# A change to a kernel

A Trainium2 kernel in Tile. Each change is traced through the code before it is run; then its result is given, and at the end why.

## The inputs

From the reference program:

~~~python
D_MODEL = 1024
BATCH = 1
SEQ = 2048
DEPTH = 1
HG_HEADS = 8
HG_DK = 128
HG_DV = D_MODEL // HG_HEADS
HG_CHUNK = 64
RET_HEADS = 8
RET_DV = D_MODEL // RET_HEADS
RET_DK = RET_DV // 2
RET_CHUNK = 128
ROPE_BASE = 10000.0
EPS = 1e-6
HG_Q = HG_HEADS * HG_DK
HG_V = HG_HEADS * HG_DV
RET_Q = RET_HEADS * RET_DK
RET_V = RET_HEADS * RET_DV
SPLITS = [HG_Q, HG_Q, HG_V, HG_V, RET_Q, RET_Q, RET_V, RET_V, D_MODEL, D_MODEL]
D_IN = sum(SPLITS)
kernel_name = "hybrid_hgrn2_retention_gated_block"
_drawn_inputs = setup_inputs
def setup_inputs(seed: int = 0) -> dict:
    key = jax.random.key(seed)
    ks = jax.random.split(key, 12)
    f32 = jnp.float32
    x = jax.random.normal(ks[0], (BATCH, SEQ, D_MODEL), f32)
    c = jax.random.normal(ks[1], (BATCH, D_MODEL), f32)
    norm_g = 1.0 + 0.05 * jax.random.normal(ks[2], (DEPTH, D_MODEL), f32)
    w_ada = 0.5 * D_MODEL ** -0.5 * jax.random.normal(ks[3], (DEPTH, D_MODEL, 3 * D_MODEL), f32)
    b_ada = 0.02 * jax.random.normal(ks[4], (DEPTH, 3 * D_MODEL), f32)
    w_in = D_MODEL ** -0.5 * jax.random.normal(ks[5], (DEPTH, D_MODEL, D_IN), f32)
    hg_lb_logits = 0.5 * jax.random.normal(ks[6], (DEPTH + 1, HG_Q), f32)
    hg_norm_g = 1.0 + 0.05 * jax.random.normal(ks[7], (DEPTH, HG_V), f32)
    ret_norm_g = 1.0 + 0.05 * jax.random.normal(ks[8], (DEPTH, RET_V), f32)
    w_out = D_MODEL ** -0.5 * jax.random.normal(ks[9], (DEPTH, D_MODEL, D_MODEL), f32)
    final_g = 1.0 + 0.05 * jax.random.normal(ks[10], (D_MODEL,), f32)
    return {"x": x, "c": c, "norm_g": norm_g, "w_ada": w_ada, "b_ada": b_ada,
            "w_in": w_in, "hg_lb_logits": hg_lb_logits, "hg_norm_g": hg_norm_g,
            "ret_norm_g": ret_norm_g, "w_out": w_out, "final_g": final_g}
def setup_inputs(seed=0):
    import zlib
    import numpy as np
    out = dict(_drawn_inputs(seed))
    spreads = {}
    factors = {'norm_g': 4.096, 'b_ada': 3.833, 'hg_lb_logits': 8.0, 'hg_norm_g': 8.0, 'ret_norm_g': 8.0}
    for name, (base, spread) in spreads.items():
        noise = np.random.default_rng([zlib.crc32(name.encode()), seed]).standard_normal(out[name].shape)
        drawn = base * np.exp(spread * noise) if base else spread * noise
        out[name] = __import__('jax').numpy.asarray(drawn.astype(out[name].dtype))
    for name, factor in factors.items():
        out[name] = (out[name] * factor).astype(out[name].dtype)
    return out
~~~

## The kernel

This version passes the check below. Parts that the changes do not touch are left out, as marked.

~~~python
from contextlib import ExitStack, contextmanager
from itertools import chain
import concourse.bass as bass
import concourse.tile as tile
from concourse import mybir
from concourse.masks import make_identity
from concourse._compat import with_exitstack
F32 = mybir.dt.float32
F32R = mybir.dt.float32r
I32 = mybir.dt.int32
U8 = mybir.dt.uint8
AF = mybir.ActivationFunctionType
ALU = mybir.AluOpType
AX = mybir.AxisListType
PSUM = bass.MemoryType.PSUM
DRAM = bass.MemoryType.DRAM
EPS = 1e-6
D = 1024
L = 2048
P = 128
KT = D // P
H = 8
NP = H // 2
SB = 1024
NSB = L // SB
BLK = 512
NBLK = SB // BLK
CH = SB // P
NQP = 4
NV = 8
NRAW = 2
RING = 9
NGA = 6
GAP = 9.0
NPD = 3
@with_exitstack
def tile_hybrid(ctx: ExitStack, tc: tile.TileContext, a: dict, out: bass.AP):
    nc = tc.nc
    V, S, G = nc.vector, nc.scalar, nc.gpsimd
    class InOrder:
        def __init__(self):
            self.on = False
        def matmul(self, **kw):
            made = nc.tensor.matmul(**kw)
            return tc.keep_in_program_order(made) if self.on else made
        def transpose(self, **kw):
            made = nc.tensor.transpose(**kw)
            return tc.keep_in_program_order(made) if self.on else made
    PE = InOrder()
    cpool = ctx.enter_context(tc.tile_pool(name="cpool", bufs=1))
    hpool = ctx.enter_context(tc.tile_pool(name="hpool", bufs=1))
    wpool = ctx.enter_context(tc.tile_pool(name="wpool", bufs=1))
    upool = ctx.enter_context(tc.tile_pool(name="upool", bufs=1))
    dpool = ctx.enter_context(tc.tile_pool(name="dpool", bufs=1, space=DRAM))
    pp = ctx.enter_context(tc.tile_pool(name="pp", bufs=1, space=PSUM))
    def dense_ps(name):
        return pp.tile([P, 512], F32, name=name, tag="pd", bufs=NPD)
    small = {"o": 2, "lv": 1}
    def small_ps(name, tag):
        return pp.tile([P, 512], F32, name=name, tag=tag, bufs=small[tag])
    def const(name, shape, src, dt=F32):
        t = cpool.tile(shape, dt, name=name, tag=name)
        nc.sync.dma_start(out=t, in_=src)
        return t
    lates = []
    def const_(name, shape, src, dt=F32):
        t = cpool.tile(shape, dt, name=name, tag=name)
        lates.append((t, src))
        return t
    def late_consts():
        m32 = upool.tile([P, 512], I32, name="m32", tag="sg", bufs=3)
        nc.sync.dma_start(out=m32[:, 0:66], in_=a["msk"])
        G.tensor_copy(
            out=msk, in_=m32[:, 0:64].rearrange("p (l t) -> p l t", l=4).unsqueeze(2).broadcast_to([P, 4, 16, 16])
        )
        G.tensor_copy(out=dmsk, in_=m32[:, 64:66].unsqueeze(1).broadcast_to([P, 16, 2]))
        for t, src in lates:
            nc.sync.dma_start(out=t, in_=src)
    ident = cpool.tile([P, P], F32, name="ident", tag="ident")
    make_identity(nc, ident)
    mhalf = cpool.tile([P, 1], F32, name="mhalf", tag="mhalf")
    V.memset(mhalf, -0.5)
    ones = cpool.tile([P, P], F32, name="ones", tag="ones")
    V.memset(ones, 1.0)
    cT = const("cT", [P, KT], a["c_t"])
    lg = const("lg", [P, 2 * H], a["lb_t"])
    def rstd_of(dst, ss, width, n, eps=None):
        if eps is None:
            G.tensor_scalar(out=ss, in0=ss, scalar1=1.0 / n, scalar2=EPS, op0=ALU.mult, op1=ALU.add)
        else:
            V.scalar_tensor_tensor(out=ss, in0=ss, scalar=1.0 / n, in1=eps, op0=ALU.mult, op1=ALU.add)
        G.tensor_tensor(out=dst, in0=ss, in1=mhalf.broadcast_to([P, width]), op=ALU.pow)
    lbt = cpool.tile([P, 4 * H], F32, name="lbt", tag="lbt")
    lb = cpool.tile([P, H], F32, name="lb", tag="lb")
    omlb = cpool.tile([P, H], F32, name="omlb", tag="omlb")
    V.tensor_tensor(out=lbt[:, 0:H], in0=lg[:, 0:H], in1=lg[:, H : 2 * H], op=ALU.max)
    V.tensor_tensor(out=lbt[:, H : 2 * H], in0=lg[:, 0:H], in1=lbt[:, 0:H], op=ALU.subtract)
    V.tensor_tensor(out=lbt[:, 2 * H : 3 * H], in0=lg[:, H : 2 * H], in1=lbt[:, 0:H], op=ALU.subtract)
    S.activation(out=lbt[:, H : 3 * H], in_=lbt[:, H : 3 * H], func=AF.Exp)
    V.tensor_tensor(out=lbt[:, 3 * H : 4 * H], in0=lbt[:, H : 2 * H], in1=lbt[:, 2 * H : 3 * H], op=ALU.add)
    V.reciprocal(lbt[:, 3 * H : 4 * H], lbt[:, 3 * H : 4 * H])
    V.tensor_tensor(out=lb, in0=lbt[:, H : 2 * H], in1=lbt[:, 3 * H : 4 * H], op=ALU.mult)
    V.tensor_scalar(out=omlb, in0=lb, scalar1=-1.0, scalar2=1.0, op0=ALU.mult, op1=ALU.add)
    sc = cpool.tile([P, KT], F32, name="sc", tag="sc")
    S.activation(out=sc, in_=cT, func=AF.Sigmoid)
    V.tensor_tensor(out=sc, in0=sc, in1=cT, op=ALU.mult)
    ng = const("ng", [P, KT], a["ng_t"])
    bad = const("bad", [P, 2 * KT], a["bada_t"])
    V.tensor_scalar(out=bad[:, KT : 2 * KT], in0=bad[:, KT : 2 * KT], scalar1=1.0, scalar2=None, op0=ALU.add)
    modp, amul = {}, {}
    was = {}
    def ada_load(kt):
        for i in range(2):
            was[kt, i] = hpool.tile([P, D], F32, name=f"wa{kt}_{i}", tag="h1", bufs=8)
            nc.sync.dma_start(out=was[kt, i], in_=a["w_ada"][kt, i])
    def ada_row_of_c():
        scb = hpool.tile([P, D], F32, name="scb", tag="h1", bufs=8)
        dgs = upool.tile([P, 2049], F32, name="dgs", tag="k", bufs=1)
        for i in range(2):
            dg = dgs[:, i * 512 : (i + 1) * 512]
            for k4 in range(4):
                kt = 4 * i + k4
                V.tensor_scalar(
                    out=dg[:, k4 * P : (k4 + 1) * P], in0=ident, scalar1=sc[:, kt : kt + 1], scalar2=None, op0=ALU.mult
                )
            ps = dense_ps(f"scp{i}")
            PE.matmul(out=ps, lhsT=ones, rhs=dg, start=True, stop=True)
            V.tensor_copy(out=scb[:, i * 512 : (i + 1) * 512], in_=ps)
        return scb
    def ada(kt, scb):
        m = cpool.tile([P, 2], F32, name=f"modp{kt}", tag=f"modp{kt}")
        for i in range(2):
            w = was[kt, i]
            V.tensor_tensor_reduce(
                out=w, in0=w, in1=scb, scale=1.0, scalar=bad[:, i * KT + kt : i * KT + kt + 1], op0=ALU.mult, op1=ALU.add,
                accum_out=m[:, i : i + 1],
            )
        V.tensor_tensor(out=m[:, 1:2], in0=m[:, 1:2], in1=ng[:, kt : kt + 1], op=ALU.mult)
        modp[kt], amul[kt] = m[:, 0:1], m[:, 1:2]
    def ada_row(j):
        acc = upool.tile([P, 512], F32, name=f"acc{j}", tag="qk", bufs=2)
        bg_ = upool.tile([P, 512], F32, name=f"gate{j}", tag="tr", bufs=3)
        nc.sync.dma_start(out=bg_, in_=a["bgate"][:, j * 512 : (j + 1) * 512].broadcast_to([P, 512]))
        for k2 in range(KT // 2):
            w = wpool.tile([P, 2, 512], F32, name=f"wg{j}_{k2}", tag="raw", bufs=NRAW)
            nc.sync.dma_start(out=w, in_=a["w_gate"][j, 2 * k2 : 2 * k2 + 2].rearrange("k p n -> p k n"))
            for i in range(2):
                kt = 2 * k2 + i
                if kt == 0:
                    V.tensor_scalar(out=acc, in0=w[:, i, :], scalar1=sc[:, 0:1], scalar2=None, op0=ALU.mult)
                else:
                    V.scalar_tensor_tensor(
                        out=acc, in0=w[:, i, :], scalar=sc[:, kt : kt + 1], in1=acc, op0=ALU.mult, op1=ALU.add
                    )
            yield
        for _ in range(3):
            yield
        ps = small_ps(f"gps{j}", "lv")
        PE.matmul(out=ps, lhsT=ones, rhs=acc, start=True, stop=True)
        V.tensor_tensor(out=bg_, in0=ps, in1=bg_, op=ALU.add)
        gate[j] = bg_
    gate = {}
    msk = cpool.tile([P, 4, 16, 16], U8, name="msk", tag="msk")
    dmsk = cpool.tile([P, 16, 2], U8, name="dmsk", tag="dmsk")
# ... lines 165 to 167 left out
    af = cpool.tile([P, 16, P], F32, name="af", tag="af")
    G.memset(af, 0.0)
    ad = cpool.tile([P, 16, 32], F32, name="ad", tag="ad")
    G.memset(ad, 0.0)
    state = [cpool.tile([P, P], F32, name=f"st{h}", tag=f"st{h}") for h in range(H)]
    rstate = [cpool.tile([P, P], F32, name=f"rs{p}", tag=f"rs{p}") for p in range(NP)]
    mT_dram = dpool.tile([H, P, L], F32, name="mT_dram", tag="mT_dram")
    class Background:
        def __init__(self):
            self.lanes = []
            self.side = []
            self.late = []
            self.since = 0.0
            self.beat = 0.0
            self.bursts = 0
            self.now = 0.0
            self.posts = []
            self.hold = None
        def burst(self):
            if self.hold is None:
                return self.one_burst()
            with tc.issue_after(self.hold):
                return self.one_burst()
# ... lines 191 to 208 left out
        def merges(self):
            for m in list(self.late):
                if m():
                    self.late.remove(m)
        def post(self, wait, fn):
            self.posts.append((self.now + wait, fn))
        def deliver(self, all_=False):
            for x in list(self.posts):
                if all_ or x[0] <= self.now:
                    self.posts.remove(x)
                    x[1]()
        def aside(self):
            done = False
            for g in list(self.side):
                try:
                    done = not next(g) or done
                except StopIteration:
                    self.side.remove(g)
                    done = True
            return done
        def tick(self, w):
            self.since += w
            self.beat += w
            self.now += w
            self.deliver()
            if self.beat >= 4.0:
                self.beat = 0.0
                self.aside()
            if self.since >= GAP:
                if self.burst():
                    self.since = 0.0
        def force(self):
            self.since = 0.0
            posted = len(self.posts) > 0
            self.deliver(True)
            return self.burst() | self.aside() | posted
        def drain(self):
            while self.force():
                pass
    bg = Background()
    held = {}
    def take(tag, cap):
        while held.get(tag, 0) >= cap:
            if not bg.force():
                raise RuntimeError(f"no {tag} is freed")
        held[tag] = held.get(tag, 0) + 1
    def give(tag, n=1):
        held[tag] -= n
    hts = {}
    def load_x(t, nm):
        halves = []
        for i in range(2):
            xt = upool.tile([P, 512], F32, name=f"{nm}{t}_{i}", tag="v", bufs=NV)
            nc.sync.dma_start(out=xt, in_=a["x"][t * P : (t + 1) * P, i * 512 : (i + 1) * 512])
            halves.append(xt)
        return halves
    def load_x2(t, nm, xt):
        nc.sync.dma_start(out=xt, in_=a["x"][t * P : (t + 1) * P, :])
        return [xt[:, 0:512], xt[:, 512:1024]]
    def x_rstd(t, xt, nm):
        sq = upool.tile([P, 512], F32, name=f"sq{nm}", tag="sg", bufs=3)
        ss = upool.tile([P, 2], F32, name=f"xss{nm}", tag="ss", bufs=4)
        for i in range(2):
            S.activation(out=sq, in_=xt[i], func=AF.Square, accum_out=ss[:, i : i + 1])
        r = upool.tile([P, 2], F32, name=f"xr{nm}", tag="rr", bufs=4)
        V.tensor_tensor(out=r[:, 0:1], in0=ss[:, 0:1], in1=ss[:, 1:2], op=ALU.add)
        rstd_of(r[:, 0:1], r[:, 0:1], 1, D)
        return r[:, 0:1]
    def pair_h(nm, i):
        t = hpool.tile([P, 2, 512], F32R, name=nm, tag=f"h{i}", bufs=8)
        return t[:, 0, :], t[:, 1, :]
    def split_h(b, kt, pre):
        hi, lo = pair_h(f"h{b}_{kt}", b % 2)
        h32 = upool.tile([P, 512], F32, name=f"h32_{b}_{kt}", tag="sg", bufs=3)
        S.activation(out=h32, in_=pre, func=AF.Identity, scale=amul[kt], bias=modp[kt])
        if b != 1:
            S.activation(out=hi, in_=h32, func=AF.Copy)
        else:
            V.tensor_copy(out=hi, in_=h32)
        last = V.tensor_tensor(out=lo, in0=h32, in1=hi, op=ALU.subtract)
        hts[b, kt] = (hi, lo)
        return last
    def first_x(t, xt, r):
        for i in range(2):
            if t < 4:
                last = S.activation(out=xt[i], in_=xt[i], func=AF.Copy, scale=r)
            else:
                last = V.tensor_scalar(out=xt[i], in0=xt[i], scalar1=r, scalar2=None, op0=ALU.mult)
        return last
    def first_tr(b, xr, kts):
        pss = []
        for kt in kts:
            ps = small_ps(f"xps{b}_{kt}", ("o", "lv")[kt % 2])
            for t in range(4):
                PE.transpose(
                    out=ps[:, t * P : (t + 1) * P], in_=xr[t][kt // 4][:, (kt % 4) * P : (kt % 4 + 1) * P], identity=ident
                )
            pss.append(ps)
        return pss
    rbs = {}
    def block_r(b):
        rb = upool.tile([P, 512], F32, name=f"rb{b}", tag="qk", bufs=2)
        for t in range(4):
            xt = []
            for i in range(2):
                xt.append(upool.tile([P, 512], F32, name=f"xt{b}_{t}_{i}", tag="tr", bufs=3))
                nc.sync.dma_start(out=xt[i], in_=a["x"][(4 * b + t) * P : (4 * b + t + 1) * P, i * 512 : (i + 1) * 512])
            yield
            r = x_rstd(t, xt, f"b{b}_{t}")
            dg = upool.tile([P, P], F32, name=f"dgr{b}_{t}", tag="dgr", bufs=1)
            G.tensor_scalar(out=dg, in0=ident, scalar1=r, scalar2=None, op0=ALU.mult)
            yield
            yield
            yield
            ps = small_ps(f"rb{b}_{t}", "lv")
            PE.matmul(out=ps[:, 0:P], lhsT=ones, rhs=dg, start=True, stop=True)
            S.activation(out=rb[:, t * P : (t + 1) * P], in_=ps[:, 0:P], func=AF.Copy)
        rbs[b] = rb
    def block_h(b):
        xs = {}
        def load(kt):
            take("v", NV)
            xs[kt] = upool.tile([P, 512], F32, name=f"xT{b}_{kt}", tag="v", bufs=NV)
            nc.sync.dma_start(out=xs[kt], in_=a["x_t"][kt, :, b * BLK : (b + 1) * BLK])
        load(0)
        load(1)
        for kt in range(KT):
            while b not in rbs:
                yield True
            x = xs[kt]
            V.tensor_tensor(out=x, in0=x, in1=rbs[b], op=ALU.mult)
            give("v")
            split_h(b, kt, x)
            if kt + 2 < KT:
                load(kt + 2)
            yield
    wseq = []
    for sb in range(NSB):
# ... lines 347 to 354 left out
    class Ring:
        def __init__(self):
            self.pairs = [(g, k2) for g in range(len(wseq)) for k2 in range(KT // 2)]
            self.raws = {}
            self.tiles = {}
            self.nraw = 0
            self.nsplit = 0
            self.nfree = 0
            self.ahead = NRAW
            self.lasts = []
        def load(self, upto):
            while self.nraw < min(upto, len(self.pairs)):
                g, k2 = self.pairs[self.nraw]
                key, src = wseq[g]
                w = wpool.tile([P, 2, 512], F32, name=f"w{key[0]}{g}_{k2}", tag="raw", bufs=NRAW)
                if key[0] == "b":
                    for j in range(2):
                        nc.sync.dma_start(out=w[:, :, j * 256 : (j + 1) * 256], in_=src[j, k2])
                else:
                    nc.sync.dma_start(out=w, in_=src[k2])
                self.raws[self.nraw] = w
                self.nraw += 1
        def pump(self, limit=RING):
            while self.nsplit < min(self.nfree + limit, KT * len(wseq)):
                i = self.nsplit
                key = wseq[i // KT][0]
                self.load(i // 2 + 1)
                w = self.raws[i // 2][:, i % 2, :]
                hi = wpool.tile([P, 512], F32R, name=f"wh{key[0]}{i}", tag="whi", bufs=RING)
                lo = wpool.tile([P, 512], F32R, name=f"wl{key[0]}{i}", tag="wlo", bufs=RING)
                S.activation(out=hi, in_=w, func=AF.Copy)
                self.lasts.append(V.tensor_tensor(out=lo, in0=w, in1=hi, op=ALU.subtract).ins)
                self.tiles[key, i % KT] = (hi, lo)
                self.nsplit += 1
                self.load(self.nsplit // 2 + self.ahead)
        def release(self):
            self.nfree += 1
            self.pump()
    ring = Ring()
    def mm3(ps, lh, rh, first, last):
        PE.matmul(out=ps, lhsT=lh[0], rhs=rh[0], start=first, stop=False)
        PE.matmul(out=ps, lhsT=lh[0], rhs=rh[1], start=False, stop=False)
        return PE.matmul(out=ps, lhsT=lh[1], rhs=rh[0], start=False, stop=last)
    def group_tok(sb, key, c, nm):
        ps = dense_ps(f"{nm}_{sb * CH + c}")
        for kt in range(KT):
            tok_step(sb, key, c, ps, kt)
        return ps
    def group_two(sb, key, c, nm):
        pss = [dense_ps(f"{nm}_{sb * CH + c + i}") for i in range(2)]
        for kt in range(KT):
            for i in range(2):
                tok_step(sb, key, c + i, pss[i], kt)
        return pss
    def group_toks(sb, key, nm, c0=0, hook=None):
        for c in range(c0, CH - 2):
            yield c, group_tok(sb, key, c, nm)
        if hook:
            hook()
        yield from zip((CH - 2, CH - 1), group_two(sb, key, CH - 2, nm))
    def tok_step(sb, key, c, ps, kt):
        hh = hts[sb * NBLK + c // 4, kt]
        t = c % 4
        mm3(
            ps, (hh[0][:, t * P : (t + 1) * P], hh[1][:, t * P : (t + 1) * P]), ring.tiles[key, kt], kt == 0, kt == KT - 1
        )
        if c == CH - 1:
            ring.release()
        bg.tick(1.0)
    def group_ch(b, key, j, nm, last=False):
        ps = dense_ps(nm)
        for kt in range(KT):
# ... lines 427 to 440 left out
    NU = 2 * NBLK
    def unit_f(h, b, i, psf, f, k):
        sg = upool.tile([P, 512], F32, name=f"sgf{h}_{b}", tag="sg", bufs=3)
        S.activation(out=sg, in_=psf, func=AF.Sigmoid)
        if i == 0:
            V.memset(f[:, :, 512:513], 1.0)
        V.tensor_scalar(
            out=f[:, i, 0:512], in0=sg, scalar1=omlb[:, h : h + 1], scalar2=lb[:, h : h + 1], op0=ALU.mult, op1=ALU.add
        )
        V.tensor_scalar(
            out=k[:, i * 512 : (i + 1) * 512], in0=f[:, i, 0:512], scalar1=-1.0, scalar2=1.0, op0=ALU.mult, op1=ALU.add
        )
    def unit_q(h, b, i, psq, q):
        sg = upool.tile([P, 512], F32, name=f"sgq{h}_{b}", tag="sg", bufs=3)
        S.activation(out=sg, in_=psq, func=AF.Sigmoid)
        V.tensor_tensor(out=q[:, i * 512 : (i + 1) * 512], in0=psq, in1=sg, op=ALU.mult)
    def tree(p, sb, f, k, q):
        nm = f"{p}_{sb}"
        NC = 4 * NU
        f0 = upool.tile([P, NU], F32, name=f"f0{nm}", tag="f0", bufs=2)
        V.tensor_copy(out=f0, in_=f[:, :, 0])
# ... lines 462 to 464 left out
        qk0 = upool.tile([P, 32 * NU], F32, name=f"qk0{nm}", tag="qk0", bufs=1)
        V.tensor_tensor(out=qk0, in0=q16[:, :, 0], in1=k16[:, :, 0], op=ALU.mult)
# ... lines 467 to 473 left out
            ps = small_ps(f"lv{nm}_{m}", "lv")
# ... lines 475 to 539 left out
        tl = upool.tile([P, NC], F32, name=f"tl{nm}", tag="tl", bufs=2)
        V.tensor_copy(out=tl.rearrange("p (j c) -> p j c", j=NU), in_=f[:, :, 0:4])
# ... lines 542 to 544 left out
        for bb in range(NBLK):
            V.transpose(out=ff[:, bb * 1024 : (bb + 1) * 1024], in_=kk[:, bb * 1024 : (bb + 1) * 1024])
            dk = dpool.tile([P, 1024], F32, name=f"dk{nm}_{bb}", tag="dk", bufs=2 * NBLK)
            def fetch(bb=bb, dk=dk):
                for j in range(4):
                    nc.sync.dma_start(
                        out=placed[32 * j : 32 * j + 32, 8 * bb : 8 * bb + 8, :].rearrange("r c (i t) -> r c i t", i=4),
                        in_=dk.rearrange("(i r) (c j t) -> j r c i t", i=4, c=8, j=4)[j],
                    )
                age[bb] = bg.now
            def store(bb=bb, dk=dk, fetch=fetch):
                nc.sync.dma_start(out=dk, in_=ff[:, bb * 1024 : (bb + 1) * 1024])
                if bb == NBLK - 1:
                    give("f")
                bg.post(4.0, fetch)
# ... lines 560 to 565 left out
    def normed(pos, v, off, nm, gn, eps=None):
        ss = upool.tile([P, 2], F32, name=f"ss{nm}", tag="ss", bufs=4)
        rr = upool.tile([P, 2], F32, name=f"rr{nm}", tag="rr", bufs=4)
        junk = upool.tile([P, P], F32, name=f"jk{nm}", tag="jk", bufs=1)
        for i in range(2):
            S.activation(out=junk, in_=pos[i], func=AF.Square, accum_out=ss[:, i : i + 1])
        rstd_of(rr, ss, 2, P, eps)
        for i in range(2):
            V.scalar_tensor_tensor(
                out=v[:, off + i * P : off + (i + 1) * P], in0=pos[i], scalar=rr[:, i : i + 1],
                in1=gn[:, i * P : (i + 1) * P], op0=ALU.mult, op1=ALU.mult,
            )
    def hgrn_out(p, b0, vs, gn):
        scaled = set()
        def scale(b):
            if b and (p, b) in us and b not in scaled:
                for j in range(2):
                    st = state[2 * p + j]
                    V.tensor_scalar(out=st, in0=st, scalar1=us[p, b][3][:, b % NBLK * 2 + j : b % NBLK * 2 + j + 1], scalar2=None, op0=ALU.mult)
                scaled.add(b)
# ... lines 586 to 629 left out
    def rotate_products(p, gc, ps):
        nm = f"{p}_{gc}"
        qk = upool.tile([P, 512], F32, name=f"qk{nm}", tag="qk", bufs=2)
        tr = upool.tile([P, 512], F32, name=f"tr{nm}", tag="tr", bufs=3)
# ... lines 634 to 642 left out
    def rotate(p, gc, qk, tr):
        nm = f"{p}_{gc}"
        qkv = qk.rearrange("p (g two d) -> p g two d", two=2, d=32)
        qsv = tr.rearrange("p (g two d) -> p g two d", two=2, d=32)
        V.tensor_tensor(out=qkv[:, :, 0, :], in0=qkv[:, :, 0, :], in1=qsv[:, :, 1, :], op=ALU.subtract)
        V.tensor_tensor(out=qkv[:, :, 1, :], in0=qkv[:, :, 1, :], in1=qsv[:, :, 0, :], op=ALU.add)
        V.transpose(out=tr, in_=qk)
        kz = upool.tile([P, 256], F32, name=f"kz{nm}", tag="kz", bufs=3)
        last = V.tensor_tensor(
            out=kz.rearrange("p (w j d) -> p w j d", w=2, j=2),
            in0=qk.rearrange("p (w s j d) -> p w s j d", w=2, s=2, j=2)[:, :, 1],
            in1=zeta[:, 2 * p : 2 * p + 4].rearrange("p (w j) -> p w j", w=2).unsqueeze(3).broadcast_to([P, 2, 2, 64]),
            op=ALU.mult,
        )
        bg.hold = last.ins
        dm = dpool.tile([512, P], F32, name=f"qkT{nm}", tag="qkT", bufs=2 * CH)
        dz = dpool.tile([P, 256], F32, name=f"kz{nm}", tag="kzd", bufs=2 * CH)
        def send():
            for i in range(4):
                nc.sync.dma_start(
                    out=dm[:, 32 * i : 32 * i + 32].rearrange("(j a) t -> a j t", a=32),
                    in_=tr[32 * i : 32 * i + 32].rearrange("a (j t) -> a j t", t=32),
                )
            nc.sync.dma_start(out=dz, in_=kz)
            for w in range(2):
                sent_qk[p + w, gc] = (dm[256 * w : 256 * w + 256], dz[:, P * w : P * w + P])
                turned_qk[p + w, gc] = bg.now
        bg.post(4.0, send)
    def retention(p, sb, vs, gn, dT, go):
# ... lines 672 to 675 left out
        def fetch(n):
            g = g0 + n
            dm, dz = sent_qk[p, g]
            qks[n] = upool.tile([P, 2, P], F32, name=f"rqk{p}_{g}", tag="rqk", bufs=NQP)
            kzs[n] = upool.tile([P, P], F32, name=f"rkz{p}_{g}", tag="rkz", bufs=NQP)
            nc.sync.dma_start(out=qks[n], in_=dm.rearrange("(s p) t -> p s t", s=2))
            nc.sync.dma_start(out=kzs[n], in_=dz)
            age[n] = bg.now
        n = nf = 0
        while n <= CH:
# ... lines 686 to 693 left out
            pt = pp.tile([P, 2, 512], F32, name=f"rt{p}_{g0 + n}", tag="rt", bufs=1)
# ... lines 695 to 707 left out
            if n < CH:
                scms[n] = upool.tile([P, 2, P], F32, name=f"scm{p}_{g0 + n}", tag="scm", bufs=2)
# ... lines 710 to 724 left out
    def gates(h, gc, ps):
        nm = f"{h}_{gc}"
        sg = upool.tile([P, 512], F32, name=f"sgg{nm}", tag="sg", bufs=3)
        S.activation(out=sg, in_=ps, func=AF.Sigmoid)
        take("ga", NGA)
        ga = upool.tile([P, 256], F32, name=f"ga{nm}", tag="ga", bufs=NGA)
        V.tensor_tensor(out=ga, in0=ps[:, 0:256], in1=sg[:, 0:256], op=ALU.mult)
        V.tensor_tensor(out=ga, in0=ga, in1=sg[:, 256:512], op=ALU.mult)
        return ga
# ... lines 734 to 739 left out
        V.tensor_tensor(out=gav, in0=gav, in1=ov, op=ALU.mult)
        if j == 1:
            give("v")
        V.tensor_tensor(out=ga[:, 0:P], in0=ga[:, 0:P], in1=ga[:, P : 2 * P], op=ALU.add)
        V.transpose(out=ga[:, P : 2 * P], in_=ga[:, 0:P])
        def store():
            for i in range(4):
                t0 = gc * P + 32 * i
                nc.sync.dma_start(
                    out=mT_dram[h, :, t0 : t0 + 32].rearrange("(j a) t -> a j t", a=32),
                    in_=ga[32 * i : 32 * i + 32, P : 2 * P].rearrange("a (j t) -> a j t", t=32),
                )
            give("ga")
        bg.post(3.0, store)
        return True
    def do_pair(sb, p, hook):
        h0 = 2 * p
        vs = []
        def keep_v(c, ps):
            take("v", NV)
            v = upool.tile([P, 512], F32, name=f"v{p}_{sb * CH + c}", tag="v", bufs=NV)
            S.activation(out=v, in_=ps, func=AF.Copy)
            vs.append(v)
        go = []
        def start_ret():
            dT = upool.tile([P, 256], F32, name=f"dT{sb}_{p}", tag="dT", bufs=1)
            nc.sync.dma_start(out=dT, in_=a["dT"][:, h0 * P : (h0 + 2) * P])
            gn = upool.tile([P, 256], F32, name=f"gr{sb}_{p}", tag="gn1", bufs=1)
            nc.sync.dma_start(out=gn, in_=a["gn"][1, p : p + 1, :].broadcast_to([P, 256]))
            bg.lanes.insert(0, retention(p, sb, vs, gn, dT, go))
        def start_hgrn():
            gn = upool.tile([P, 256], F32, name=f"gh{sb}_{p}", tag="gn0", bufs=1)
            nc.sync.dma_start(out=gn, in_=a["gn"][0, p : p + 1, :].broadcast_to([P, 256]))
            bg.lanes.append(hgrn_out(p, sb * NBLK, vs, gn))
        def do_a(hook_last=None):
            for tag in "fkq":
                take(tag, 1)
            f = upool.tile([P, NU, 513], F32, name=f"f{p}_{sb}", tag="f", bufs=1)
            k = upool.tile([P, NU * 512 + 1], F32, name=f"k{p}_{sb}", tag="k", bufs=1)
            q = upool.tile([P, NU * 512], F32, name=f"q{p}_{sb}", tag="q", bufs=1)
            for bb in range(NBLK):
                b = sb * NBLK + bb
                for j in range(2):
                    h, i = h0 + j, 2 * bb + j
                    if hook_last and i == 2 * NBLK - 1:
                        hook_last()
                    unit_f(h, b, i, group_ch(b, ("a", sb, p), 2 * j, f"gf{h}_{b}"), f, k)
                    hook("a", 2 * i)
                    unit_q(h, b, i, group_ch(b, ("a", sb, p), 2 * j + 1, f"gq{h}_{b}", bb == NBLK - 1 and j == 1), q)
                    hook("a", 2 * i + 1)
            return tree(p, sb, f, k, q)
        def do_b(hook_last):
            if p % 2 == 0:
                made = []
                for c, ps in group_toks(sb, ("b", sb, p), f"gr{p}", 0, hook_last):
                    with tc.issue_after(ring.lasts[-3]):
                        made.append((p, sb * CH + c, *rotate_products(p, sb * CH + c, ps)))
                    if c != CH - 2:
                        with tc.issue_after(ring.lasts[-1]):
                            for m in made:
                                rotate(*m)
                        made = []
        def do_c():
            for c, ps in group_toks(sb, ("c", sb, p), f"gv{p}", len(vs)):
                keep_v(c, ps)
        if p == 0:
            for nm in ("cos", "sin"):
                rot[nm] = upool.tile([P, 256], F32, name=f"{nm}{sb}", tag=nm, bufs=1)
                nc.sync.dma_start(out=rot[nm], in_=a[nm][:, sb * 256 : (sb + 1) * 256])
        if sb == 0 and p == 0:
            first = startup()
            PE.on = True
            for c, ps in enumerate(first):
                keep_v(c, ps)
            do_c()
            bg.lanes.append(do_a())
            bg.since = GAP - 4.0
            start_hgrn()
            do_b(start_ret)
            go.append(True)
            bg.since = GAP - 12.0
        else:
            made = do_a(start_ret if p % 2 else None)
            next(made)
            do_b(start_ret)
            bg.lanes.append(made)
            start_hgrn()
            go.append(True)
            bg.since = GAP - (8.0 if p % 2 else 12.0)
            do_c()
        for j in range(2):
            h = h0 + j
            for c, ps in group_toks(sb, ("d", sb, h), f"gg{h}"):
                gc = sb * CH + c
                ga = gates(h, gc, ps)
                bg.late.append(lambda h=h, gc=gc, ga=ga, c=c: merge(h, gc, ga, vs[c]))
                bg.merges()
                hook(f"g{j}", c)
    def steps(gen, n):
        for _ in range(n):
            if next(gen, None):
                raise RuntimeError("not ready")
    wod = {}
    def load_wo(nh):
        for k2 in range(KT // 2):
            w = wpool.tile([P, 2, 512], F32, name=f"wr{k2}_{nh}", tag="raw", bufs=NRAW)
            nc.sync.dma_start(out=w, in_=a["w_o"][k2, nh])
            for i in range(2):
                hi, lo = pair_h(f"wo{k2}_{nh}_{i}", nh)
                S.activation(out=hi, in_=w[:, i, :], func=AF.Copy)
                V.tensor_tensor(out=lo, in0=w[:, i, :], in1=hi, op=ALU.subtract)
                wod[2 * k2 + i, nh] = (hi, lo)
            yield
    mts = {}
    def out_m(t):
        mts[t] = []
        if t == 0:
            take("k", 1)
            pro["mr"] = upool.tile([P, 2049], F32, name="mr", tag="k", bufs=1)
        both = pro["mr"][:, t % 2 * 1024 : t % 2 * 1024 + 1024]
        for q4 in range(2):
# ... lines 861 to 865 left out
            hi = wpool.tile([P, 512], F32R, name=f"mh{t}_{q4}", tag="whi", bufs=RING)
            lo = wpool.tile([P, 512], F32R, name=f"ml{t}_{q4}", tag="wlo", bufs=RING)
            S.activation(out=hi, in_=mr, func=AF.Copy)
            V.tensor_tensor(out=lo, in0=mr, in1=hi, op=ALU.subtract)
            mts[t].append((hi, lo))
    pro = {}
    def hook(sb, p, g, c):
        if g == "a" and p == 0 and c < 4 and sb:
            if c == 0:
                pro["h"] = block_h(2 * sb + 1)
                while 2 * sb + 1 not in rbs:
                    bg.force()
            steps(pro["h"], 2)
        if g == "g0" and p == NP - 1 and sb + 1 < NSB and c == 0:
            bg.side.append(block_r(2 * sb + 2))
        if g == "g1" and p == NP - 1 and sb + 1 < NSB:
            if c == 0:
                bg.side.append(block_r(2 * sb + 3))
            if c == 3:
                pro["h"] = block_h(2 * sb + 2)
                while 2 * sb + 2 not in rbs:
                    bg.force()
            if c > 2:
                steps(pro["h"], (3, 3, 2, 0, 0)[c - 3])
        if g == "g1" and p == NP - 1 and sb == NSB - 1:
            if c == 0:
                pro["a"] = chain(ada_row(0), ada_row(1))
            steps(pro["a"], (4, 2, 3, 3)[c] if c < 4 else 1)
            if c == 3:
                pro["w"] = load_wo(0)
            if c > 3:
                steps(pro["w"], 1)
            if c == 6:
                out_m(0)
    @contextmanager
    def behind():
        traced = nc.cur_bb.bb.instructions
        with ExitStack() as order:
            for e in (mybir.EngineType.Activation, mybir.EngineType.DVE, mybir.EngineType.PE, mybir.EngineType.Pool):
                before = next((i for i in reversed(traced) if i.engine == e), None)
                if before is not None:
                    order.enter_context(tc.issue_after(before))
            yield
    def startup():
        xr = [load_x(t, "xt") for t in range(4)]
        ring.ahead = 1
        ada_load(0)
        ring.load(1)
        ada_load(1)
        ada_load(2)
        with behind():
            scb = ada_row_of_c()
        tr, xn, rn = {}, [], []
        with behind():
            for t in range(4):
                first_x(t, xr[t], x_rstd(t, xr[t], f"f{t}"))
            for kt in range(2):
                tr[kt] = first_tr(0, xr, (kt,))[0]
        with behind():
            ada(0, scb)
            ada(1, scb)
        pss = [dense_ps(f"gv0_{c}") for c in range(3)]
        pss.append(small_ps("gv0_3", "o"))
        for kt in range(KT):
            if kt + 3 < KT:
                ring.load((kt + 3) // 2 + 1)
                ada_load(kt + 3)
            if kt + 3 == KT:
                both = [
                    upool.tile([P, 2048], F32, name="xnq", tag="q", bufs=1), upool.tile([P, 2052], F32, name="xnf", tag="f", bufs=1)
                ]
                for t in range(4):
                    xn.append(load_x2(4 + t, "xn", both[t // 2][:, t % 2 * 1024 : t % 2 * 1024 + 1024]))
            with behind():
                if kt % 2 == 0:
                    ring.pump(kt + 2)
                split_h(0, kt, tr[kt])
            with behind():
                if kt + 2 < KT:
                    ada(kt + 2, scb)
                    tr[kt + 2] = first_tr(0, xr, (kt + 2,))[0]
                elif kt + 2 == KT:
                    rn = [x_rstd(4 + t, xn[t], f"f{4 + t}") for t in range(2)]
                else:
                    rn += [x_rstd(4 + t, xn[t], f"f{4 + t}") for t in range(2, 4)]
                    for t in range(4):
                        first_x(4 + t, xn[t], rn[t])
            with behind():
                for c in range(4):
                    tok_step(0, ("c", 0, 0), c, pss[c], kt)
        with behind():
            for kt in range(KT):
                split_h(1, kt, first_tr(1, xn, (kt,))[0])
        ring.ahead = NRAW
        with behind():
            ring.pump()
            late_consts()
        return pss
    for sb in range(NSB):
        for p in range(NP):
            do_pair(sb, p, lambda g, c: hook(sb, p, g, c))
    for _ in pro["a"]:
        pass
    pro["w"] = load_wo(1)
    fg = []
    fgs = upool.tile([P, 2052], F32, name="fgs", tag="f", bufs=1)
    for j in range(2):
        t = fgs[:, j * 512 : (j + 1) * 512]
        nc.sync.dma_start(out=t, in_=a["fg"][:, j * 512 : (j + 1) * 512].broadcast_to([P, 512]))
        fg.append(t)
    xts, sss = {}, {}
    def out_half(t, nh):
        if nh == 0:
            take("v", NV)
            take("v", NV)
            xts[t] = load_x(t, "xo")
            sss[t] = upool.tile([P, 2], F32, name=f"oss{t}", tag="ss", bufs=4)
        xt, ss = xts[t], sss[t]
        ps = dense_ps(f"ops{t}_{nh}")
        for kt in range(KT):
            hi, lo = mts[t][kt // 4]
            s0 = (kt % 4) * P
            mm3(ps, (hi[:, s0 : s0 + P], lo[:, s0 : s0 + P]), wod[kt, nh], kt == 0, kt == KT - 1)
            bg.tick(1.0)
        yt = upool.tile([P, 512], F32, name=f"y{t}_{nh}", tag="sg", bufs=3)
        V.tensor_tensor(out=yt, in0=ps, in1=gate[nh], op=ALU.mult)
        V.tensor_tensor(out=xt[nh], in0=xt[nh], in1=yt, op=ALU.add)
        S.activation(out=yt, in_=xt[nh], func=AF.Square, accum_out=ss[:, nh : nh + 1])
        if nh == 0:
            return
        r = upool.tile([P, 2], F32, name=f"or{t}", tag="rr", bufs=4)
        V.tensor_tensor(out=r[:, 0:1], in0=ss[:, 0:1], in1=ss[:, 1:2], op=ALU.add)
        rstd_of(r[:, 0:1], r[:, 0:1], 1, D)
        for i in range(2):
            V.scalar_tensor_tensor(out=xt[i], in0=xt[i], scalar=r[:, 0:1], in1=fg[i], op0=ALU.mult, op1=ALU.mult)
            nc.sync.dma_start(out=out[t * P : (t + 1) * P, i * 512 : (i + 1) * 512], in_=xt[i])
        give("v", 2)
    order = [(t, nh) for nh in range(2) for t in range(3)] + [(t, nh) for t in range(3, L // P) for nh in range(2)]
    for t, nh in order:
        while len(mts) < min(t + 3, L // P):
            if len(mts) == CH:
                bg.drain()
            out_m(len(mts))
        out_half(t, nh)
        if t < 2 and nh == 0:
            steps(pro["w"], 2)
    bg.drain()
def _constants():
    import numpy as np
    f = np.float32
    inv = (f(1.0) / np.power(f(10000.0), np.linspace(0.0, 1.0, 32, dtype=f))).astype(f)
    ang = (np.arange(L, dtype=f)[:, None] * inv[None, :]).astype(f).astype(np.float64)
    cos, sin = np.cos(ang).astype(f), np.sin(ang).astype(f)
    cos_t = cos.reshape(16, P, 32).transpose(1, 0, 2).reshape(P, 512)
# ... lines 1020 to 1024 left out
    dT = np.where(rel >= 0, 0.125 / xi[:, :, None], 0.0)
    dT = dT.transpose(1, 0, 2).reshape(P, H * P)
# ... lines 1027 to 1041 left out
def _layout(x, c, norm_g, w_ada, b_ada, w_in, hg_lb_logits, hg_norm_g, ret_norm_g, w_out, final_g):
    import numpy as np
    def cols(o, n):
        return np.arange(o, o + n)
    w = np.asarray(w_in)[0]
    def tiles(idx, n):
        return w[:, idx].reshape(KT // 2, 2, P, n).transpose(0, 2, 1, 3)
    wa, wb, wc, wd = [], [], [], []
# ... lines 1050 to 1056 left out
    def per_part(v):
        return np.asarray(v).reshape(-1, P).T
# ... lines 1059 to 1079 left out
def kernel(**inputs):
# ... lines 1081 to 1087 left out
    for name, arr in arrays.items():
        feeds[f"in_{name}_dram"] = arr
        args[name] = nc.dram_tensor(f"in_{name}_dram", arr.shape, _mybir.dt.from_np(arr.dtype), kind="ExternalInput").ap()
    out = nc.dram_tensor("out_0_dram", (L, D), _mybir.dt.float32, kind="ExternalOutput").ap()
# ... lines 1092 to 1096 left out
~~~

## The check

Each version is built for the chip and then run in the instruction-level simulator with its race detector on. The run must end, and the outputs must be finite and agree with the reference within bounds. A version can fail by a data race, a semaphore race, a deadlock, NaN or inf, wrong values, a read of memory that it has not written, or a refusal by the build. The simulator fills memory that was never written with NaN and refuses most reads of bytes that still belong to an earlier tile. Tile gives a tile its slot at its first write; tiles of one tag take their slots in the order in which the code first writes them, while other ready work may be reordered; a deadlock over slots is found when the kernel is built. The race detector takes semaphore waits and drains, with what follows from them, as order. Queue order serves between TensorE's matmuls and transposes, except in the row-tile case below; on another engine it does not order a compute instruction's write after an earlier compute instruction's read, whatever the distance. It also counts as data races, when nothing orders them, two engines on one PSUM bank and 32-partition quadrant, reads included; two matmuls from different row tiles of one tiling mode into one bank and quadrant; and two Pool instructions in which different Q7 cores both read or both write the same 16 partitions, the cores being counted from each operand's start partition. A wait on an engine's compute instruction covers its earlier compute instructions. Most reads of SBUF or PSUM bytes last written under another tensor's name are refused, padding included.

## Change 1, to the kernel above

~~~diff
--- before.py
+++ after.py
@@ -33,6 +33,7 @@
 NGA = 6
 GAP = 9.0
 NPD = 3
+LAG = 3
 @with_exitstack
 def tile_hybrid(ctx: ExitStack, tc: tile.TileContext, a: dict, out: bass.AP):
     nc = tc.nc
@@ -111,7 +112,11 @@
     was = {}
     def ada_load(kt):
         for i in range(2):
-            was[kt, i] = hpool.tile([P, D], F32, name=f"wa{kt}_{i}", tag="h1", bufs=8)
+            if kt % 2 or not kt:
+                was[kt, i] = hpool.tile([P, D], F32, name=f"wa{kt}_{i}", tag="h1", bufs=8)
+            elif i == 0:
+                both = upool.tile([P, 2049], F32, name=f"wa{kt}", tag="k", bufs=1)
+                was[kt, 0], was[kt, 1] = both[:, 0:D], both[:, D : 2 * D]
             nc.sync.dma_start(out=was[kt, i], in_=a["w_ada"][kt, i])
     def ada_row_of_c():
         scb = hpool.tile([P, D], F32, name="scb", tag="h1", bufs=8)
@@ -255,21 +260,27 @@
     def give(tag, n=1):
         held[tag] -= n
     hts = {}
-    def load_x(t, nm):
-        halves = []
+    def load_x(t, n=2, nm="xn"):
+        halves = {}
         for i in range(2):
-            xt = upool.tile([P, 512], F32, name=f"{nm}{t}_{i}", tag="v", bufs=NV)
-            nc.sync.dma_start(out=xt, in_=a["x"][t * P : (t + 1) * P, i * 512 : (i + 1) * 512])
-            halves.append(xt)
-        return halves
-    def load_x2(t, nm, xt):
+            for tt in range(t, t + n):
+                halves[tt, i] = upool.tile([P, 512], F32, name=f"{nm}{tt}_{i}", tag="v", bufs=NV)
+                nc.sync.dma_start(out=halves[tt, i], in_=a["x"][tt * P : (tt + 1) * P, i * 512 : (i + 1) * 512])
+        return [[halves[tt, i] for i in range(2)] for tt in range(t, t + n)]
+    def load_x2(t, xt):
         nc.sync.dma_start(out=xt, in_=a["x"][t * P : (t + 1) * P, :])
         return [xt[:, 0:512], xt[:, 512:1024]]
-    def x_rstd(t, xt, nm):
-        sq = upool.tile([P, 512], F32, name=f"sq{nm}", tag="sg", bufs=3)
+    def x_rstd(t, xt, nm, both=False):
         ss = upool.tile([P, 2], F32, name=f"xss{nm}", tag="ss", bufs=4)
         for i in range(2):
-            S.activation(out=sq, in_=xt[i], func=AF.Square, accum_out=ss[:, i : i + 1])
+            sq = upool.tile([P, 512], F32, name=f"sq{nm}_{i}", tag=("sg", "tr")[both and i], bufs=3)
+            if both and i:
+                V.tensor_tensor_reduce(
+                    out=sq, in0=xt[i], in1=xt[i], scale=1.0, scalar=0.0, op0=ALU.mult, op1=ALU.add,
+                    accum_out=ss[:, i : i + 1],
+                )
+            else:
+                S.activation(out=sq, in_=xt[i], func=AF.Square, accum_out=ss[:, i : i + 1])
         r = upool.tile([P, 2], F32, name=f"xr{nm}", tag="rr", bufs=4)
         V.tensor_tensor(out=r[:, 0:1], in0=ss[:, 0:1], in1=ss[:, 1:2], op=ALU.add)
         rstd_of(r[:, 0:1], r[:, 0:1], 1, D)
@@ -277,34 +288,25 @@
     def pair_h(nm, i):
         t = hpool.tile([P, 2, 512], F32R, name=nm, tag=f"h{i}", bufs=8)
         return t[:, 0, :], t[:, 1, :]
-    def split_h(b, kt, pre):
-        hi, lo = pair_h(f"h{b}_{kt}", b % 2)
-        h32 = upool.tile([P, 512], F32, name=f"h32_{b}_{kt}", tag="sg", bufs=3)
-        S.activation(out=h32, in_=pre, func=AF.Identity, scale=amul[kt], bias=modp[kt])
-        if b != 1:
-            S.activation(out=hi, in_=h32, func=AF.Copy)
+    def split_h(b, kt, pre, part=None):
+        if part:
+            hi, lo = hts[b, kt]
         else:
-            V.tensor_copy(out=hi, in_=h32)
-        last = V.tensor_tensor(out=lo, in0=h32, in1=hi, op=ALU.subtract)
-        hts[b, kt] = (hi, lo)
-        return last
-    def first_x(t, xt, r):
-        for i in range(2):
-            if t < 4:
-                last = S.activation(out=xt[i], in_=xt[i], func=AF.Copy, scale=r)
-            else:
-                last = V.tensor_scalar(out=xt[i], in0=xt[i], scalar1=r, scalar2=None, op0=ALU.mult)
-        return last
-    def first_tr(b, xr, kts):
-        pss = []
-        for kt in kts:
-            ps = small_ps(f"xps{b}_{kt}", ("o", "lv")[kt % 2])
-            for t in range(4):
-                PE.transpose(
-                    out=ps[:, t * P : (t + 1) * P], in_=xr[t][kt // 4][:, (kt % 4) * P : (kt % 4 + 1) * P], identity=ident
-                )
-            pss.append(ps)
-        return pss
+            hi, lo = hts[b, kt] = pair_h(f"h{b}_{kt}", b % 2)
+        sl = slice(0, 512) if part is None else slice(part, part + 256)
+        n = sl.stop - sl.start
+        hi, lo = hi[:, sl], lo[:, sl]
+        h32 = upool.tile([P, 512], F32, name=f"h32_{b}_{kt}_{sl.start}", tag="sg", bufs=3)[:, 0:n]
+        S.activation(out=h32, in_=pre[:, 0:n], func=AF.Identity, scale=amul[kt], bias=modp[kt])
+        S.activation(out=hi, in_=h32, func=AF.Copy)
+        return V.tensor_tensor(out=lo, in0=h32, in1=hi, op=ALU.subtract)
+    def first_tr(t0, xs, kt):
+        ps = small_ps(f"xps{t0}_{kt}", "lv" if t0 else "o")
+        for n, t in enumerate(range(t0, t0 + (2 if t0 else 4))):
+            PE.transpose(
+                out=ps[:, n * P : (n + 1) * P], in_=xs[t][kt // 4][:, (kt % 4) * P : (kt % 4 + 1) * P], identity=ident
+            )
+        return ps
     rbs = {}
     def block_r(b):
         rb = upool.tile([P, 512], F32, name=f"rb{b}", tag="qk", bufs=2)
@@ -802,16 +804,15 @@
         def do_c():
             for c, ps in group_toks(sb, ("c", sb, p), f"gv{p}", len(vs)):
                 keep_v(c, ps)
+        if sb == 0 and p == 0:
+            for pss in startup():
+                for ps in pss:
+                    keep_v(len(vs), ps)
         if p == 0:
             for nm in ("cos", "sin"):
                 rot[nm] = upool.tile([P, 256], F32, name=f"{nm}{sb}", tag=nm, bufs=1)
                 nc.sync.dma_start(out=rot[nm], in_=a[nm][:, sb * 256 : (sb + 1) * 256])
         if sb == 0 and p == 0:
-            first = startup()
-            PE.on = True
-            for c, ps in enumerate(first):
-                keep_v(c, ps)
-            do_c()
             bg.lanes.append(do_a())
             bg.since = GAP - 4.0
             start_hgrn()
@@ -906,61 +907,96 @@
                 if before is not None:
                     order.enter_context(tc.issue_after(before))
             yield
+    def tile_steps(cs, pss, kt):
+        wh, wl = ring.tiles[("c", 0, 0), kt]
+        for n in range(3):
+            for c in cs:
+                hi, lo = (z[:, c % 4 * P : (c % 4 + 1) * P] for z in hts[c // 4, kt])
+                PE.matmul(
+                    out=pss[c], lhsT=(hi, hi, lo)[n], rhs=(wh, wl, wh)[n], start=n == 0 and kt == 0, stop=n == 2 and kt == KT - 1
+                )
     def startup():
-        xr = [load_x(t, "xt") for t in range(4)]
+        xq = upool.tile([P, 2048], F32, name="xq", tag="q", bufs=1)
+        xf = upool.tile([P, 2052], F32, name="xf", tag="f", bufs=1)
+        xs = [load_x2(t, (xq, xf)[t // 2][:, t % 2 * 1024 : t % 2 * 1024 + 1024]) for t in range(4)]
         ring.ahead = 1
         ada_load(0)
         ring.load(1)
         ada_load(1)
-        ada_load(2)
+        PE.on = True
         with behind():
             scb = ada_row_of_c()
-        tr, xn, rn = {}, [], []
+        xs += load_x(4)
+        ada_load(2)
+        ring.load(2)
+        ada_load(3)
+        rs, tr = {}, {}
         with behind():
             for t in range(4):
-                first_x(t, xr[t], x_rstd(t, xr[t], f"f{t}"))
-            for kt in range(2):
-                tr[kt] = first_tr(0, xr, (kt,))[0]
-        with behind():
+                rs[t] = x_rstd(t, xs[t], f"f{t}", True)
+                S.activation(out=xs[t][0], in_=xs[t][0], func=AF.Copy, scale=rs[t])
+            tr[0, 0] = first_tr(0, xs, 0)
             ada(0, scb)
-            ada(1, scb)
+            ring.pump(1)
+            split_h(0, 0, tr[0, 0])
         pss = [dense_ps(f"gv0_{c}") for c in range(3)]
         pss.append(small_ps("gv0_3", "o"))
+        two = pp.tile([P, 2, 512], F32, name="gv0_45", tag="rt", bufs=1)
+        pss += [two[:, 0, :], two[:, 1, :]]
+        for s in range(KT + LAG):
+            k1 = s - LAG
+            if s + 4 < KT:
+                ada_load(s + 4)
+            if s == 3:
+                xs += load_x(6)
+            with behind():
+                if s + 1 < KT:
+                    tr[0, s + 1] = first_tr(0, xs, s + 1)
+                if -1 <= k1 < KT - 1:
+                    tr[4, k1 + 1] = first_tr(4, xs, k1 + 1)
+                if s < KT:
+                    tile_steps(range(4), pss, s)
+                if k1 >= 0:
+                    tile_steps((4, 5), pss, k1)
+            with behind():
+                if s + 1 < KT:
+                    ada(s + 1, scb)
+                    ring.pump(s + 2)
+                if s < 2:
+                    for t in (2 * s, 2 * s + 1):
+                        S.activation(out=xs[t][1], in_=xs[t][1], func=AF.Copy, scale=rs[t])
+                if s + 3 in (LAG + 1, LAG + 2):
+                    t = s + 6 - LAG
+                    rs[t] = x_rstd(t, xs[t], f"f{t}")
+                    for i in range(2):
+                        V.tensor_scalar(out=xs[t][i], in0=xs[t][i], scalar1=rs[t], scalar2=None, op0=ALU.mult)
+                if -1 <= k1 < KT - 1:
+                    split_h(1, k1 + 1, tr[4, k1 + 1], 0)
+                if s + 1 < KT:
+                    split_h(0, s + 1, tr[0, s + 1])
+                if s in (6, 7):
+                    rs[s] = x_rstd(s, xs[s], f"f{s}")
+                    for i in range(2):
+                        V.tensor_scalar(out=xs[s][i], in0=xs[s][i], scalar1=rs[s], scalar2=None, op0=ALU.mult)
+            if s == KT - 1:
+                yield pss[0:4]
+        ring.ahead = NRAW
+        tr[6, 0] = first_tr(6, xs, 0)
+        with behind():
+            split_h(1, 0, tr[6, 0], 256)
+        yield pss[4:6]
+        pss += [dense_ps(f"gv0_{c}") for c in (6, 7)]
         for kt in range(KT):
-            if kt + 3 < KT:
-                ring.load((kt + 3) // 2 + 1)
-                ada_load(kt + 3)
-            if kt + 3 == KT:
-                both = [
-                    upool.tile([P, 2048], F32, name="xnq", tag="q", bufs=1), upool.tile([P, 2052], F32, name="xnf", tag="f", bufs=1)
-                ]
-                for t in range(4):
-                    xn.append(load_x2(4 + t, "xn", both[t // 2][:, t % 2 * 1024 : t % 2 * 1024 + 1024]))
-            with behind():
-                if kt % 2 == 0:
-                    ring.pump(kt + 2)
-                split_h(0, kt, tr[kt])
-            with behind():
-                if kt + 2 < KT:
-                    ada(kt + 2, scb)
-                    tr[kt + 2] = first_tr(0, xr, (kt + 2,))[0]
-                elif kt + 2 == KT:
-                    rn = [x_rstd(4 + t, xn[t], f"f{4 + t}") for t in range(2)]
-                else:
-                    rn += [x_rstd(4 + t, xn[t], f"f{4 + t}") for t in range(2, 4)]
-                    for t in range(4):
-                        first_x(4 + t, xn[t], rn[t])
-            with behind():
-                for c in range(4):
-                    tok_step(0, ("c", 0, 0), c, pss[c], kt)
+            if kt + 1 < KT:
+                tr[6, kt + 1] = first_tr(6, xs, kt + 1)
+                with behind():
+                    split_h(1, kt + 1, tr[6, kt + 1], 256)
+            tile_steps((6, 7), pss, kt)
+            ring.release()
+            bg.tick(2.0)
         with behind():
-            for kt in range(KT):
-                split_h(1, kt, first_tr(1, xn, (kt,))[0])
-        ring.ahead = NRAW
-        with behind():
-            ring.pump()
             late_consts()
-        return pss
+        yield pss[6:8]
     for sb in range(NSB):
         for p in range(NP):
             do_pair(sb, p, lambda g, c: hook(sb, p, g, c))
@@ -978,7 +1014,7 @@
         if nh == 0:
             take("v", NV)
             take("v", NV)
-            xts[t] = load_x(t, "xo")
+            xts[t] = load_x(t, 1, "xo")[0]
             sss[t] = upool.tile([P, 2], F32, name=f"oss{t}", tag="ss", bufs=4)
         xt, ss = xts[t], sss[t]
         ps = dense_ps(f"ops{t}_{nh}")
~~~

### Trace

1. Hunks in order.
 - `LAG = 3` is added.
 - `ada_load`: for kt 2, 4, 6 the weights go to one `k` tile (bufs=1) instead of two `h1` tiles.
 - `load_x` allocates `n` token tiles, half 0 of all first, in tag `v` (bufs=8). `load_x2` loses its name argument.
 - `x_rstd` gets a VectorE option with tag `tr`. `split_h` gets 256-column parts. `first_x` is removed, and `first_tr` uses `o` for t0=0 and `lv` (bufs=1) otherwise.
 - `do_pair` consumes `startup()` as a generator and calls `keep_v` at each yield. `PE.on` moves inside it.
 - `tile_steps` and the rewritten `startup` touch tags `q`, `f`, `v`, `k`, `h1`, `o`, `lv`, `pd`, `rt`, and the ring.
 - The output path calls `load_x(t, 1, "xo")[0]`.

2. `ada_load` and tag `k`. `dgs` is first, then `wa2`, whose writer waits for the two `scp` matmuls. `wa4` is traced at s=0 and waits for `ada(2)`, traced at s=1. `wa6` at s=2 waits for `ada(4)` at s=3. Does `ada(2)` need anything behind `wa4`? Its inputs are `wa2`, `scb`, `bad` and `ng`, all loaded earlier. No cycle arises. The width is 2D = 2048 within 2049.

3. Tag `h1`, 8 slots. Order: wa0 (2), wa1 (2), scb, wa3 (2), wa5 first half = 8. Next come wa5 second half (s=1), h1_0 (s=2), wa7 twice (s=3), h1_1 (s=3), h1_2 (s=4), h1_3 (s=5), h1_4 (s=6), h1_5 (s=7), h1_6 (s=8), h1_7 (s=9).
 Frees: wa0 two before the loop, wa1 two at s=0, wa3 two at s=2, wa5 two at s=4, wa7 two and scb at s=6. That is 11 frees for 11 later allocations, each free traced before its taker needs it. The tag holds.

4. PSUM. `o` has two slots: tr[0,0] takes one, `gv0_3` the other. tr[0,s+1] waits for `split_h(0, s)`, traced one trip earlier. `lv` has one slot: tr[4,k] waits for the read in `split_h(1, k-1)`, also one trip earlier. `two` takes `rt`, one [P,2,512] tile of two banks, the same shape as the retention tile. `pd` has three slots, taken by c = 0..2, and `gv0_6`, `gv0_7` come after their copies. In isolation these close.

5. Order of the transposes against scaling of tiles 4 and 5. The condition `s + 3 in (LAG + 1, LAG + 2)` gives s=1 with t = 1+6-3 = 4, and s=2 with t = 5. The transpose tr[4,0] is traced when k1+1 = 0, so k1 = -1 and s = 2, in the first `behind()` block of that trip. Scaling of `xs[5]` is in the second block of s=2.
 So `first_tr(4, xs, 0)` reads `xs[5][0]` unscaled, and the in-place `V.tensor_scalar` then waits for it. This is no race, since Tile tracks the write after the read. It is a logical error: token tile 5, feature slice kt=0, enters without its rstd. The x rows are standard normal over 1024, so rstd is near 1 within a few percent. Whether that one slice exceeds the bounds cannot be told from the code.
 Tile 4 is scaled at s=1, in time. Tiles 6 and 7 are scaled at s=6 and 7, before `tr[6, 0]`.

6. Scalar tags. `rr` has four slots: rs[0..3] fill them. rs[4] at s=1 needs rs[0], last used at s=0. rs[5] at s=2 needs rs[1], also used at s=0. rs[6] and rs[7] need rs[2] and rs[3], used at s=1. All these readers are traced earlier, so the tag is satisfied.

7. Tag `v`, 8 slots, with the first writes in code order.
 - Before the loop, `load_x(4)`: xn4_0, xn5_0, xn4_1, xn5_1.
 - At s=3, `load_x(6)`: xn6_0, xn7_0, xn6_1, xn7_1. All 8 slots are now used.
 - After s=7, `yield pss[0:4]` leads to `keep_v` for c = 0..3, each a new `v` tile written by `S.activation(out=v, in_=ps, func=AF.Copy)`.
 The `held` counter does not count the xn tiles, so `take("v", NV)` passes at 1..4 and forces nothing.

8. Which slots are free at that yield? Half 0 of tiles 4 and 5 is read by tr[4,kt] for kt//4 == 0, the last being kt=3 at k1=2, s=5. Those two free up and serve c=0 and c=1. Half 1 of tiles 4 and 5 is read for kt = 4..7. The last is tr[4,7], with k1=6, at s=9. Tiles 6 and 7 are read from `tr[6, 0]` onwards, after s=10. So the copies for c=2 and c=3 need xn4_1 and xn5_1, both held until tr[4,7].

9. Can tr[4,7] be reached while those copies wait? At s=8 the first block traces tr[4,6] into `lv`, whose previous user tr[4,5] was read by `split_h(1, 5, ...)` traced at s=7, before the yield. That proceeds. The second block of s=8 runs `split_h(1, 6, tr[4, 6], 0)`, whose first instruction is `S.activation(out=h32, in_=pre[:, 0:n], func=AF.Identity, ...)`.
 That block is under `behind()`, which takes `next((i for i in reversed(traced) if i.engine == e), None)`. For Activation the latest traced instruction is the `keep_v` copy of c=3: the s=8 first block traces TensorE work only. `tc.issue_after(before)` therefore puts the read of tr[4,6] after the c=3 copy.

10. Closing the loop: the c=3 copy waits for a `v` slot; the slot waits for tr[4,7] at s=9; tr[4,7] needs the single `lv` slot, freed only when `split_h(1, 6)` has read tr[4,6]; that read is held behind the c=3 copy. Reordering cannot break it, because every edge is an explicit order, a slot wait or a data dependency. Could another `v` slot free up? The remaining ones are xn6 and xn7 halves, whose last readers are later in TensorE program order (`PE.on = True`), and the v tiles of c=0 and c=1, read only later. None can.

11. Did the old code have this wait? There the `v` tiles were xt0..3, whose last transposes (kt=7) were traced before the copies, and tiles 4..7 sat in `q` and `f`. The new placement removes that slack.

12. Remaining places. `split_h` parts 0 and 256 write disjoint columns of one pair, kept in `hts`. The `tile_steps` start and stop flags open one group per bank. `ring.release()` runs eight times for the group, as before. `load_x(t, 1, "xo")[0]` returns a list of two halves. `xq` and `xf` precede `do_a`'s q and f. No earlier fault appears.

13. Weighing: the slot cycle in steps 8 to 10 is certain on every schedule and is met while the kernel is being built. The unscaled slice of step 5 would only show in a finished run. The forecast is a deadlock over the `v` slots, found by the build.

Verdict before the run: it deadlocks (chance of passing: 4 in 100).

### Result

The version deadlocked.

~~~text
DeadlockException: Deadlock detected!
Tile dT0_1_3125 (needed by I-3126, InstDMACopy from kernel.py::768) is waiting for a slot of tag 'dT' of pool 'upool' (bufs=1); all of that tag's slots are held by dT0_0_1640.
Tile gr0_1_3127 (needed by I-3128, InstDMACopy from kernel.py::770) is waiting for a slot of tag 'gn1' of pool 'upool' (bufs=1); all of that tag's slots are held by gr0_0_1642.
Tile gh0_1_3243 (needed by I-3244, InstDMACopy from kernel.py::774) is waiting for a slot of tag 'gn0' of pool 'upool' (bufs=1); all of that tag's slots are held by gh0_0_1103.
Tile cos1_9544 (needed by I-9545, InstDMACopy from kernel.py::814) is waiting for a slot of tag 'cos' of pool 'upool' (bufs=1); all of that tag's slots are held by cos0_825.
Tile sin1_9546 (needed by I-9547, InstDMACopy from kernel.py::814) is waiting for a slot of tag 'sin' of pool 'upool' (bufs=1); all of that tag's slots are held by sin0_827.
Tile wha9_688 (needed by I-690, InstActivation from kernel.py::387) is waiting for a slot of tag 'whi' of pool 'wpool' (bufs=9); all of that tag's slots are held by wha8_682, whc0_224, whc1_262, whc2_298, whc3_347, whc4_416, whc5_460, whc6_506, whc7_550.
Tile f1_0_2942 (needed by I-2980, InstMemset from kernel.py::448) is waiting for a slot of tag 'f' of pool 'upool' (bufs=1); all of that tag's slots are held by f0_0_829.
Tile wa1_2_692 (needed by I-693, InstDMACopy from kernel.py::376) is waiting for a slot of tag 'raw' of pool 'wpool' (bufs=2); all of that tag's slots are held by wa1_0_554, wa1_1_686.
Tile v0_2_618 (needed by I-619, InstActivation from kernel.py::763) is waiting for a slot of tag 'v' of pool 'upool' (bufs=8); all of that tag's slots are held by v0_0_614, v0_1_616, xn4_1_162, xn5_1_164, xn6_0_378, xn6_1_382, xn7_0_380, xn7_1_384.
Tile xps4_7_636 (needed by I-637, InstMatmult from kernel.py::48) is waiting for a slot of tag 'lv' of pool 'pp' (bufs=1); all of that tag's slots are held by xps4_6_622.
[cut]
~~~

## Trying a fix

Step 10's loop: `v0_2` waits on `v`, where `xn4_1` and `xn5_1` await `xps4_7`, itself waiting for `lv` held by `xps4_6`. Tiles 6 and 7 belong in `k`, spare after `ada(6)`. Step 5's late scaling of tile 5 is mended too.

~~~diff
--- before.py
+++ after.py
@@ -948,6 +948,7 @@
             if s + 4 < KT:
                 ada_load(s + 4)
-            if s == 3:
-                xs += load_x(6)
+            if s == 6:
+                xk = upool.tile([P, 2049], F32, name="xk", tag="k", bufs=1)
+                xs += [load_x2(t, xk[:, t % 2 * 1024 : t % 2 * 1024 + 1024]) for t in (6, 7)]
             with behind():
                 if s + 1 < KT:
@@ -966,6 +967,6 @@
                     for t in (2 * s, 2 * s + 1):
                         S.activation(out=xs[t][1], in_=xs[t][1], func=AF.Copy, scale=rs[t])
-                if s + 3 in (LAG + 1, LAG + 2):
-                    t = s + 6 - LAG
+                if s + 3 in (LAG, LAG + 1):
+                    t = s + 7 - LAG
                     rs[t] = x_rstd(t, xs[t], f"f{t}")
                     for i in range(2):
~~~

Four `v` slots stay free for c = 0..3; c = 4..7 take those of tiles 4 and 5, whose last transposes are traced before the second yield. That also prevents the same loop at c = 4 and 5 through `tr[6, 2]`. `xk` follows `ada(6)` and ends before `do_a` needs `k`. Scaling at s = 0 and 1 finds `rr` slots free. An unseen later fault is the remaining risk; passing is likely. Chance of passing: 83 in 100.

The patched version passed the check.

The patch cures the fault for the check: the build now ends and the outputs agree, though the patched version was not run on a chip. The move to `k` gives up part of the early load, which is now traced at s = 6 instead of s = 3 and waits for `ada(6)`. The earlier scaling of tiles 4 and 5 was never run alone, so it is not proven that the check needs it.

## Why change 1 failed

A `v` slot passes on only after the last reader of its tile, and `behind()` puts a block's Activation work after the latest traced Activation instruction. Both rules are in the printed code and the slot rule. A `keep_v` copy traced between two `lv` reads therefore must not need a slot that is freed only by an `lv` transpose which itself waits for the second of those reads. Before the change, the last transposes of the tiles in `v` were traced ahead of the copies.

On a chip. The build stops while the instructions are being ordered, so no program exists and nothing reaches a chip.

The trace in hindsight. The forecast was right: steps 8 to 10 decided it, and the message bears out their slot waits. The `issue_after` edge is not printed there but follows from `behind()`. Step 4 is false in "tr[0,0] takes one, `gv0_3` the other": slots go at first write, and at s=0 `tr[0, 1]` is written before `gv0_3`, so `tr[0, 1]` takes the second slot and `gv0_3` takes the one that `split_h(0, 0, ...)` frees. The conclusion there stands. Step 5's second fault is real in the code, with its effect on the output not run. The patched version lacks it, since tiles 4 and 5 are scaled at s=0 and s=1, before `tr[4, 0]`.

To carry over. When a prefetch moves into a tag that later copies also use, count the slots held at each copy, and, where none is free, check that at least one held slot has a last use that does not depend, through slot waits, data dependencies or order edges such as those of `issue_after`, on that same copy.
